# A change to a kernel

A Trainium2 kernel in raw Bass. Each change is traced through the code before it is run; then its result is given, and at the end why.

## The inputs

From the reference program:

~~~python
D_MODEL = 1024
BATCH = 1
SEQ = 256
DEPTH = 2
N_MIXERS = 3
D_PLE = 256
NORM_EPS = 1e-6
Q_BLOCK = 128
NEG_INF = -1e30
MLA_HEADS = 16
MLA_Q_RANK = 384
MLA_KV_RANK = 256
MLA_NOPE = 64
MLA_ROPE = 32
MLA_V = 64
ROPE_THETA = 10000.0
DIL_PATTERNS = ((128, 1), (512, 4), (2048, 16))
DIL_GROUPS = len(DIL_PATTERNS)
DIL_HEADS = 16
DIL_HEAD_DIM = 64
REL_BUCKETS = 32
REL_MAX_DIST = 2048
FOX_HEADS = 16
FOX_HEAD_DIM = 64
D_FF = -(-8 * D_MODEL // (3 * 256)) * 256
HEAD_DIM = 64
N_MIX_HEADS = D_MODEL // HEAD_DIM
CONV_WIDTH = D_MODEL // 4
CONV_GROUPS = CONV_WIDTH // HEAD_DIM
RET_HEADS = (N_MIX_HEADS - CONV_GROUPS) // 2
MOBA_HEADS = N_MIX_HEADS - CONV_GROUPS - RET_HEADS
RET_WIDTH = RET_HEADS * HEAD_DIM
MOBA_WIDTH = MOBA_HEADS * HEAD_DIM
IN_COLS = 4 * RET_WIDTH + 3 * MOBA_WIDTH + 3 * CONV_WIDTH
CONV_K = 3
RET_CHUNK = 128
MOBA_BLOCK = 256
MOBA_TOPK = 3
MOBA_Q_CHUNK = 16
REL_MAX_DIST_2 = 128
ROPE_BASE = 10000.0
DN_ALPHA = (2.0 * DEPTH) ** 0.25
def setup_inputs(seed=0):
    out = dict(first_inputs(seed))
    for name, value in second_inputs(seed + 1).items():
        if name != "x":
            out[name + "_2"] = value
    return out
def setup_inputs(seed=0):
    import zlib
    import numpy as np
    out = dict(_drawn_inputs(seed))
    spreads = {}
    factors = {'rel_bias_2': 4.709}
    for name, (base, spread) in spreads.items():
        noise = np.random.default_rng([zlib.crc32(name.encode()), seed]).standard_normal(out[name].shape)
        drawn = base * np.exp(spread * noise) if base else spread * noise
        out[name] = jnp.asarray(drawn.astype(out[name].dtype))
    for name, factor in factors.items():
        out[name] = (out[name] * factor).astype(out[name].dtype)
    return out
~~~

## The kernel

This version passes the check below. Parts that the changes do not touch are left out, as marked.

~~~python
from contextlib import ExitStack, contextmanager
import math
import numpy as np
import concourse.bass as bass
from concourse import mybir
F32 = mybir.dt.float32
F32R = mybir.dt.float32r
I32 = mybir.dt.int32
BF16 = mybir.dt.bfloat16
ALU = mybir.AluOpType
ACT = mybir.ActivationFunctionType
AX = mybir.AxisListType
P = 128
SEQ = 256
TB = SEQ // P
D = 1024
KT = D // P
D_FF = 2816
FT = D_FF // P
BANK = 512
W = 2048
SLOTS = 6
GROUP = 6
LEAD = 4
HOLD = 3
LANES = 3
MLA_Q, MLA_KV, NOPE, ROPE, MLA_V = 384, 256, 64, 32, 64
MLA_A = MLA_Q + MLA_KV + ROPE
MLA_HD = NOPE + ROPE
MLA_GROUP = 4
MLA_STEPS = 16 // MLA_GROUP
DIL = ((128, 1), (512, 4), (2048, 16))
NG = len(DIL)
PAIRS = 8
HD = 64
RH = 6
RW = RH * HD
BUCKETS = 32
CAUSAL_W = P + 2 * P
SPAN = 3 * P
NEG = -1e30
RMS_EPS, LN_EPS = 1e-6, 1e-5
# ... lines 43 to 45 left out
PROJ_N, FFN_OUT_N = KT // 2, FT // 2
# ... lines 47 to 60 left out
CHUNKS = sum(n * len(ws) for _, n, ws in STAGES)
C_MLA_A = 0
PIECES = tuple((0, kt * BANK, BANK, kt) for kt in range(4)) + tuple((1, kt * BANK, BANK, kt) for kt in range(4)) + (
    (2, 0, 4 * (MLA_A - BANK), 0), (2, 4 * (MLA_A - BANK), 4 * (MLA_A - BANK), 4))
# ... lines 65 to 70 stand in the diff
C_L2 = C_TAIL1 + TAIL1
C_L3 = C_L2 + len(MIX2_WIDTHS) + TAIL2
FIRST = (C_TAIL0, C_TAIL1, C_L2 + len(MIX2_WIDTHS), C_L3 + len(MIX2_WIDTHS))
C_WO = FIRST
C_IN = tuple(c + PROJ_N for c in FIRST)
C_OUT = tuple(c + FT for c in C_IN)
# ... lines 77 to 83 stand in the diff
TURN_HALVES = tuple((n + 3) // 4 for n in TURN_TILES)
TURN_BANKS = tuple(TB * n for n in TURN_HALVES)
BANKS_BEFORE = tuple(sum(TURN_BANKS[:t]) for t in range(len(TURN_TILES)))
TURN_AT = {T_MLA_C: (0, 1, 2, 7), T_PLE0: (2, 3, 4, 5), T_FFN0: (7, 0, 1, 2), T_DIL: (0, 1, 2, 3), T_FFN1: (5, 6, 7, 2),
# ... lines 88 to 91 left out
PAIRS_AT = ((4, 5), (6, 7), (2, 3))
# ... lines 93 to 99 left out
PAIRED = tuple(FT - BEGUN[t] for t in T_FFN)
# ... lines 101 to 103 left out
GAINED = (T_MLA, T_MLA_C, T_FFN0, T_DIL, T_FFN1)
# ... lines 105 to 108 left out
def turn_parts(t, tb):
    for k in range(TURN_HALVES[t]):
        b = tb * TURN_HALVES[t] + k
        yield b, turn_at(t)[b], range(4 * k, min(4 * k + 4, TURN_TILES[t]))
# ... lines 113 to 116 left out
def rows_before(t):
# ... lines 118 to 124 stand in the diff
    bias_tiles = nc.dram_tensor("bias_tiles", [heads_all, P, 2 * P], F32, kind="Internal").ap()
    ctx = ExitStack()
    with ctx:
        def sb(name, shape, dt=F32, at=ctx):
            return at.enter_context(nc.sbuf_tensor(name, shape, dt))
        def sem(name):
            return ctx.enter_context(nc.semaphore(name))
        with ExitStack() as part:
            raw = sb("raw", [P, SLOTS, W], F32, part)
        w_lo = sb("w_lo", [P, SLOTS, W], F32R)
        w_hi = sb("w_hi", [P, SLOTS, W], F32R)
        h = sb("h", [P, TB, D])
        t1 = sb("t1", [P, TB, D])
        xt_both = sb("xt_both", [P, 2, KT, SEQ], F32R)
        xt_hi, xt_lo = xt_both[:, 0], xt_both[:, 1]
        ot_hi = sb("ot_hi", [P, KT, SEQ], F32R)
        ot_lo = sb("ot_lo", [P, KT, SEQ], F32R)
        p_raw = sb("p_raw", [P, 2, 2, SEQ])
        gbuf = sb("gbuf", [P, 2, D])
        ident = sb("ident", [P, P])
        mask = sb("mask", [P, CAUSAL_W])
        gains = sb("gains", [P, len(GAINED), KT])
        fconv = sb("fconv", [P, 2, FT, 3])
        mconv = sb("mconv", [P, 2, 2, 3])
        rcos = sb("rcos", [P, TB, HD // 2])
        rsin = sb("rsin", [P, TB, HD // 2])
        pos_i = sb("pos_i", [P, TB], I32)
        pos_f = sb("pos_f", [P, TB])
        inv_f = sb("inv_f", [P, ROPE // 2])
        cos_p = sb("cos_p", [P, TB, ROPE // 2])
        sin_p = sb("sin_p", [P, TB, ROPE // 2])
        stat = sb("stat", [P, 3 * TB])
        bn6 = sb("bn6", [P, TB, 2, 6])
        mv = sb("mv", [P, TB, 2])
        var = sb("var", [P, 2 * RH])
        rstd = sb("rstd", [P, 2 * RH])
        newton = sb("newton", [P, 2 * RH])
        nhalf = sb("nhalf", [P, 2 * RH])
# ... lines 163 to 175 left out
        with ExitStack() as part:
# ... lines 177 to 179 left out
            a_rows = sb("a_rows", [P, TB, MLA_A], F32, part)
            k_rot = sb("k_rot", [P, TB, ROPE], F32, part)
# ... lines 182 to 199 left out
        with ExitStack() as part:
# ... lines 201 to 204 left out
            mqk = sb("mqk", [P, RH // 2, 2, SEQ], F32, part)
# ... lines 206 to 211 stand in the diff
        cv = lanes[:, :, :, :].rearrange("p a l t -> p (a l t)")[:, 0:4 * SEQ].rearrange("p (b f t) -> p b f t", b=2, f=2)
        def by_head(a, k):
            return a.rearrange("p (h k) -> p h k", k=k)
        psum = ctx.enter_context(nc.psum_tensor("psum", [P, 8, BANK], F32))
        flat = psum[:, :, :].rearrange("p b n -> p (b n)")
        logits = psum[:, 2:2 + RH, 0:CAUSAL_W]
        near, far = slice(0, P), slice(P, CAUSAL_W)
        ret_stats = psum[:, 2, RW:RW + 6 * RH].rearrange("p (k n) -> p k n", n=2 * RH)
# ... lines 220 to 225 stand in the diff
        landed = [sem(f"landed{s}") for s in range(SLOTS)]
        piece_in = [sem(f"piece{k}_in") for k in range(len(PIECES))]
        piece_hi = sem("piece_hi")
        piece_lo = sem("piece_lo")
# ... lines 230 to 232 left out
        chunk_used = sem("chunk_used")
# ... lines 234 to 239 stand in the diff
        bias_src_in = sem("bias_src_in")
# ... lines 241 to 254 left out
        r_ready = sem("r_ready")
        r_turned = sem("r_turned")
        ra_ready = sem("ra_ready")
# ... lines 258 to 261 left out
        h_squared = sem("h_squared")
# ... lines 263 to 270 left out
        a_copied = sem("a_copied")
        ang_ready = sem("ang_ready")
        sincos = sem("sincos")
# ... lines 274 to 331 left out
        dve_step = sem("dve_step")
# ... lines 333 to 335 left out
        def _(sp):
            def load_x(tb):
                sp.dma_start(h[:, tb, :], x[tb * P:(tb + 1) * P, :]).then_inc(x_in[tb], 16)
            def stream(name, i, u, c):
                width = STAGE_WIDTHS[name][u]
                off = sum(STAGE_WIDTHS[name][:u])
                if c >= SLOTS:
                    sp.wait_ge(chunk_used, c - SLOTS + 1)
                src = weights[name][i, :, off:off + width]
                sp.dma_start(raw[:, c % SLOTS, 0:width], src).then_inc(landed[c % SLOTS], 16)
# ... lines 346 to 368 stand in the diff
                    for u in range(len(widths)):
                        if c == C_ROWS:
                            sp.wait_ge(brow_out, NG + 1)
                            for g in range(NG + 1):
# ... lines 373 to 379 stand in the diff
                    cols = slice(half * BANK, (half + 1) * BANK)
                    sp.wait_ge(rows_ready, rows_of(len(TURN_TILES), tb, half))
                    sp.dma_start(out[tb * P:(tb + 1) * P, cols], h[:, tb, cols]).then_inc(stored, 16)
            sp.wait_ge(stored, 16 * 2 * TB)
        @block.gpsimd
        def _(pool):
            for k, (c, at, n, _) in enumerate(PIECES):
                cols = slice(at, at + n)
                pool.wait_ge(piece_hi, k + 1)
                nc.gpsimd.tensor_tensor(w_lo[:, c, cols], raw[:, c, cols], w_hi[:, c, cols].bitcast(F32),
                                        ALU.subtract).then_inc(piece_lo, 1)
            for c in range(C_MLA, CHUNKS):
                s, width = c % SLOTS, WIDTHS[c]
                pool.wait_ge(hi_split, c + 1 - C_MLA)
                nc.gpsimd.tensor_tensor(w_lo[:, s, 0:width], raw[:, s, 0:width], w_hi[:, s, 0:width].bitcast(F32),
                                        ALU.subtract).then_inc(lo_split, 1)
        @block.tensor
        def _(pe):
            def mm(dst, lhsT, rhs, start, stop):
                return nc.tensor.matmul(dst, lhsT, rhs, start=start, stop=stop)
            def split_x(dst, x_hi, x_lo, hi, lo, start, stop):
                mm(dst, x_hi, hi, start, False)
                mm(dst, x_hi, lo, False, False)
                return mm(dst, x_lo, hi, False, stop)
# ... lines 404 to 407 left out
            def chunk(c, cols):
                if c >= C_MLA:
                    pe.wait_ge(lo_split, c + 1 - C_MLA)
                s = c % SLOTS
                n = W // cols
                return (w_hi[:, s, 0:n * cols].rearrange("p (k n) -> p k n", n=cols),
                        w_lo[:, s, 0:n * cols].rearrange("p (k n) -> p k n", n=cols))
            def arrive(t, tb, kt):
                if t is not None and kt % 4 == 0:
                    pe.wait_ge(xt_ready, BANKS_BEFORE[t] + tb * TURN_HALVES[t] + kt // 4 + 1)
            def rows_product(c, cols, kts, lhs, banks, first, last, t=None):
                hi, lo = chunk(c, cols)
# ... lines 420 to 436 left out
            def begin_tiles(t, c, then):
                held = BEGUN[t]
                def part(k, hi, lo, tb):
                    tok = slice(tb * P, (tb + 1) * P)
                    firsts, bank = ROWS_AT[t][0], ROWS_AT[t][tb][k]
                    if tb == 1 and bank in firsts:
                        pe.wait_ge(rows_copied, TB * BEGUN_BEFORE[t] + firsts.index(bank) + 1)
                    for kt in range(KT):
                        arrive(t, tb, kt)
                        ins = split_x(psum[:, bank, 0:2 * P], xt_hi[:, kt, tok], xt_lo[:, kt, tok],
                                      hi[:, kt, :], lo[:, kt, :], kt == 0, kt == KT - 1)
                    ins.then_inc(chunk_used if tb == 1 else rows_made, 1)
                views = []
                for k in range(held):
                    if k == held - 1:
                        turn_block(t, 1)
                    views.append(chunk(c + k, 2 * P))
                    part(k, *views[k], 0)
                def turn_back(k):
                    pe.wait_ge(rows_copied, TB * BEGUN_BEFORE[t] + held + k + 1)
                    for half in range(2):
                        for tb in range(TB):
                            at = half * SEQ + tb * P
                            ins = nc.tensor.transpose(psum[:, TURNED_AT[t][k], at:at + P],
                                                      first_rows[:, k, tb, half * P:(half + 1) * P], ident[:, :])
                    ins.then_inc(rows_turned, 1)
                for k in range(held):
                    part(k, *views[k], 1)
                    if k > 0:
                        turn_back(k - 1)
                then()
                turn_back(held - 1)
# ... lines 469 to 530 left out
            def wide_end(c, n, lhs, at, then, late, down=False, ready=lambda k: None):
# ... lines 532 to 541 left out
                for k, view in enumerate(views):
# ... lines 543 to 549 left out
                    ins.then_inc(chunk_used, 1)
            def turn_block(t, tb, src=h):
                turn_tiles(t, tb, src, True)
            def turn_tiles(t, tb, src, wait=False):
                for k, (b, bank, kts) in enumerate(turn_parts(t, tb)):
                    if wait:
                        pe.wait_ge(rows_ready, rows_of(t, tb, k))
                    for n, kt in enumerate(kts):
                        ins = nc.tensor.transpose(psum[:, bank, n * P:(n + 1) * P], src[:, tb, kt * P:(kt + 1) * P], ident[:, :])
                    ins.then_inc(turned, 1)
            def turn_r(count, t):
                pe.wait_ge(r_ready, count)
                for tb in range(TB):
                    ins = mm(psum[:, R_AT[t], tb * P:(tb + 1) * P], rstd[:, tb:tb + 1].to_broadcast([P, P]), ident[:, :], True, True)
                ins.then_inc(r_turned, 1)
            xt = (xt_hi, xt_lo)
            def ffn(l):
                t = T_FFN[l]
                held = BEGUN[t]
                def hidden_tile(u):
                    k = u - held
                    if k > 0:
                        pe.wait_ge(hidden_ready, l * FT + (1, held)[k - 1] if k < LANES else l * FT + u - LANES + 1)
# ... lines 573 to 579 stand in the diff
                    hidden_tile(u)
                for m in range(FFN_OUT_N - HOLD):
# ... lines 582 to 589 left out
            def wo_part(l, m):
                hi, lo = chunk(C_WO[l] + m, D)
                return lambda tb, midway=None: wide_block(tb, m, hi, lo, PROJ_N, ot, y_at("wo", l), False, midway)
            def ple(l, t, then):
# ... lines 594 to 599 left out
                gate3 = chunk(C_GATE[l] + 3, D)
                wide_block(0, 3, *gate3, PROJ_N, xt, gate_at).then_inc(gate0_ready, 1)
                pe.wait_ge(p_ready, l + 1)
                proj = chunk(C_PROJ[l], D)
                wide_block(0, 0, *proj, 1, ot, proj_at).then_inc(y0_ready, 1)
# ... lines 605 to 632 stand in the diff
            pe.wait_ge(a_copied, 1)
            turn_tiles(T_MLA_C, 0, a_rows)
# ... lines 635 to 637 left out
            pe.wait_ge(a_copied, TB)
# ... lines 639 to 811 left out
            def d_step(pair):
# ... lines 813 to 818 left out
                d_turn(pair, 1)
# ... lines 820 to 826 stand in the diff
            for pair in range(PAIRS - 1):
                d_step(pair)
            last = PAIRS - 1
            d_scores(last, 1)
            pe.wait_ge(d_ready, 2)
            pe.wait_ge(d_maxed, 4 * last + 1)
            wide_chunk(C_WO[1], 0, PROJ_N, ot, y_at("wo", 1), second=lambda: pe.wait_ge(d_maxed, 4 * last + 2))
# ... lines 834 to 844 left out
            wo1(1).then_inc(chunk_used, 1)
            wo2(1).then_inc(chunk_used, 1)
            turn_block(T_FFN1, 0)
            wo3(1).then_inc(chunk_used, 1)
            ffn(1)
            ple(1, T_PLE1, T_MIX2)
            for l in (2, 3):
# ... lines 852 to 856 left out
                def mix_part(k, hi, lo, tb):
                    b, half = divmod(k, 2)
                    arrive(t, tb, 4 * half)
                    tok = slice(tb * P, (tb + 1) * P)
# ... lines 861 to 945 left out
        def _(act):
# ... lines 947 to 956 left out
            def turn_hi_block(t, dst, tb):
                tok = slice(tb * P, (tb + 1) * P)
                for b, at, kts in turn_parts(t, tb):
                    act.wait_ge(turned, BANKS_BEFORE[t] + b + 1)
                    for n, kt in enumerate(kts):
                        src = psum[:, at, n * P:(n + 1) * P]
                        if t in GAINED:
                            ins = nc.scalar.activation(dst[:, kt, tok], src, ACT.Copy, scale=table_of(gains, GAINED, t, kt))
                    if t not in GAINED:
                        ins = nc.scalar.activation(dst[:, kts.start:kts.stop, tok],
                                                   psum[:, at, 0:len(kts) * P].rearrange("p (k t) -> p k t", t=P), ACT.Copy)
                    ins.then_inc(turned_hi, 1)
# ... lines 969 to 971 left out
            def h_squares(tb):
                squares(tb, h[:, tb, :], 2 * TB + tb).then_inc(h_squared, 1)
# ... lines 974 to 997 left out
            def copy_rows(t, tb, ks):
                for k in ks:
                    if tb == 0:
                        act.wait_ge(rows_made, BEGUN_BEFORE[t] + k + 1)
                    else:
                        act.wait_ge(chunk_used, FIRST_OF[t] + k + 1)
                    nc.scalar.activation(first_rows[:, k, tb, :], psum[:, ROWS_AT[t][tb][k], 0:2 * P],
                                         ACT.Copy).then_inc(rows_copied, 1)
            def load_gain(row, slot):
                act.dma_start(gbuf[:, slot, :], gain_rows[row:row + 1, :].to_broadcast([P, D])).then_inc(g_in[slot], 16)
            def ffn(l):
# ... lines 1009 to 1011 left out
                for u in range(FT):
                    if u >= held:
                        k = (u - held) % LANES
                        first = PAIRS_AT[k][0]
                        act.wait_ge(chunk_used, C_IN[l] + u + 1)
                        nc.scalar.activation(rest[:, k], psum[:, first:first + 2, SEQ:2 * SEQ], ACT.Copy).then_inc(rest_ready, 1)
# ... lines 1018 to 1020 left out
                    if u + 2 < BEGUN[T_FFN[l]]:
# ... lines 1022 to 1027 stand in the diff
                for m in range(1, FFN_OUT_N - 1):
                    ahead(C_OUT[l] + m, LEAD)
                last = C_OUT[l] + FFN_OUT_N - 1
                if l < 2:
                    border((T_PLE0, T_PLE1)[l], ("out", l), last, False)
# ... lines 1033 to 1038 left out
            def ple(l, then):
                for m in range(PROJ_N - 1):
                    ahead(C_GATE[l] + m, LEAD)
                for tb in range(TB):
                    if tb == 0:
                        act.wait_ge(gate0_ready, l + 1)
                    else:
                        ahead(C_GATE[l] + PROJ_N - 1, LEAD)
                        act.wait_ge(chunk_used, C_PROJ[l])
                    nc.scalar.activation(t1[:, tb, :], flat[:, 2 * tb * BANK:(2 * tb + 2) * BANK],
                                         ACT.Sigmoid).then_inc(sig_ready, 1)
                border(then, None, C_PROJ[l], then == T_DIL)
            pieces = [0]
            def hi_piece(count=1):
                for k in range(pieces[0], pieces[0] + count):
                    c, at, n, _ = PIECES[k]
# ... lines 1055 to 1069 stand in the diff
            ahead(C_MLA, 2)
            def a_squares(tb):
                act.wait_ge(a_copied, tb + 1)
                nc.scalar.activation(unused[tb][:, 0:MLA_Q], a_rows[:, tb, 0:MLA_Q], ACT.Square, scale=MLA_Q ** -0.5,
                                     accum_out=stat[:, tb:tb + 1])
                nc.scalar.activation(unused[tb][:, MLA_Q:MLA_Q + MLA_KV], a_rows[:, tb, MLA_Q:MLA_Q + MLA_KV],
                                     ACT.Square, scale=MLA_KV ** -0.5,
                                     accum_out=stat[:, TB + tb:TB + tb + 1]).then_inc(squared, 1)
# ... lines 1078 to 1091 stand in the diff
                turn_hi_block(T_MLA_C, xt_hi, tb)
            a_squares(1)
            def bias_copy(g):
                n, (bank, at) = 16 if g < NG else RH, BIAS_AT[g]
                act.wait_ge(bias_made, g + 1)
                nc.scalar.activation(brow[at:at + n, g, :], psum[at:at + n, bank, 0:SPAN], ACT.Copy).then_inc(brow_out, 1)
# ... lines 1098 to 1100 left out
            def mla_heads(at):
                c = C_MLA + 3 * at
                if at == 0:
                    ahead(c)
                    act.wait_ge(ra_ready, 1)
# ... lines 1106 to 1111 left out
                act.wait_ge(chunk_used, c + 1)
# ... lines 1113 to 1119 left out
                for tb in range(TB):
                    ins = nc.scalar.activation(k_rows[:, tb, :, 0:NOPE],
                                               psum[:, 5, tb * gk:(tb + 1) * gk].rearrange("p (h d) -> p h d", d=NOPE), ACT.Copy,
                                               scale=rstd[:, 6 + tb:7 + tb])
# ... lines 1124 to 1246 left out
            for u in range(6):
# ... lines 1248 to 1254 stand in the diff
            last = PAIRS - 1
            d_exp(last, 0)
            ahead(C_WO[1])
            d_exp(last, 1)
            d_pcopy(last, 0)
            d_out(last - 1)
# ... lines 1261 to 1270 left out
            for l in (2, 3):
# ... lines 1272 to 1278 left out
                for b in range(3):
# ... lines 1280 to 1283 left out
                    for tb in range(TB):
                        src = psum[:, b % 2 + 2 * tb, :]
# ... lines 1286 to 1335 left out
        def _(dve):
            v = nc.vector
            steps = [0, None, 0]
            def step(ins):
                steps[0] += 1
                ins.then_inc(dve_step, 1)
                dve.wait_ge(dve_step, steps[0] if steps[1] is None else steps[0] + steps[1] * steps[2])
# ... lines 1343 to 1371 left out
            def rsqrt_of(src, eps):
                rounds = [of_col(k) for k in src]
                for k in src:
                    ins = v.tensor_scalar(var[:, k:k + 1], src[k], eps, None, ALU.add)
                step(ins)
# ... lines 1377 to 1383 stand in the diff
            def rms_r():
                rms_rs[0] += 1
                dve.wait_ge(h_squared, TB * rms_rs[0])
                rsqrt_of({k: stat[:, 2 * TB + k:2 * TB + k + 1] for k in range(TB)}, RMS_EPS).then_inc(r_ready, 1)
# ... lines 1388 to 1390 left out
            def y_ready(y, tb):
                if tb == 0:
                    dve.wait_ge(y0_ready, YS.index(y) + 1)
                else:
                    dve.wait_ge(chunk_used, y_chunk(*y) + 1)
            def add_rms_y(y, slot, load, t):
                dve.wait_ge(g_in[slot], 16 * load)
                for tb in range(TB):
                    y_ready(y, tb)
                    rows = y_rows(y, tb)
                    def gain(half):
                        cols = slice(half * BANK, (half + 1) * BANK)
# ... lines 1403 to 1412 left out
                    for half in range(2):
                        cols = slice(half * BANK, (half + 1) * BANK)
# ... lines 1415 to 1417 left out
            def turn_lo_block(t, hi, lo, tb, hi_here=False):
                tok = slice(tb * P, (tb + 1) * P)
                for b, at, kts in turn_parts(t, tb):
                    if hi_here:
                        dve.wait_ge(turned, BANKS_BEFORE[t] + b + 1)
                        for n, kt in enumerate(kts):
                            ins = v.tensor_scalar(hi[:, kt, tok], psum[:, at, n * P:(n + 1) * P],
                                                  table_of(gains, GAINED, t, kt), None, ALU.mult)
                        ins.then_inc(turned_hi, 1)
                    dve.wait_ge(turned_hi, BANKS_BEFORE[t] + b + 1)
                    tiles = lambda a: a[:, kts.start:kts.stop, tok]
                    wide = lambda a: a[:, 0:len(kts) * P].rearrange("p (k t) -> p k t", t=P)
                    if t in GAINED:
                        for n, kt in enumerate(kts):
                            ins = v.scalar_tensor_tensor(lo[:, kt, tok], psum[:, at, n * P:(n + 1) * P],
                                                         table_of(gains, GAINED, t, kt),
                                                         hi[:, kt, tok].bitcast(F32), ALU.mult, ALU.subtract)
                    else:
                        ins = v.tensor_tensor(tiles(lo), wide(psum[:, at, :]), tiles(hi).bitcast(F32), ALU.subtract)
                    ins.then_inc(xt_ready, 1)
# ... lines 1438 to 1440 left out
            def ffn(l):
                t = T_FFN[l]
                held = BEGUN[t]
                def tile(u, i):
# ... lines 1445 to 1458 left out
                    else:
# ... lines 1460 to 1464 left out
                        v.scalar_tensor_tensor(s[:, 2:], g[:, 0:SEQ - 2], cw[0], s[:, 2:], ALU.mult,
                                               ALU.add).then_inc(conv_ready, 1)
                    dve.wait_ge(gate_ready, l * FT + j + 1)
                    hi = ht_hi[:, j, :] if i is None else ht_hi[:, bass.ds(j, 1), :].rearrange("p a t -> p (a t)")
                    lo = ht_lo[:, j, :] if i is None else ht_lo[:, bass.ds(j, 1), :].rearrange("p a t -> p (a t)")
                    step(v.tensor_tensor(up, up, gate[:, u % LANES, :], ALU.mult))
                    step(v.tensor_copy(hi, up))
                    v.tensor_tensor(lo, up, hi.bitcast(F32), ALU.subtract).then_inc(hidden_ready, 1)
                full = PAIRED[l] // LANES
                for u in range(held):
                    tile(u, None)
                with loop(full, LANES * (4 if l < 2 else 5)) as i:
                    for u in range(held, held + LANES):
                        tile(u, i)
# ... lines 1479 to 1484 stand in the diff
                for tb in range(TB):
                    dve.wait_ge(sig_ready, TB * l + tb + 1)
                    y_ready(("proj", l), tb)
                    rows = flat[:, (4 + 2 * tb) * BANK:(6 + 2 * tb) * BANK]
                    for half in range(2):
                        cols = slice(half * BANK, (half + 1) * BANK)
                        step(v.tensor_tensor(rows[:, cols], rows[:, cols], t1[:, tb, cols], ALU.mult))
                        v.tensor_tensor(h[:, tb, cols], rows[:, cols], h[:, tb, cols], ALU.add).then_inc(rows_ready, 1)
                    turn_lo_block(then, xt_hi, xt_lo, tb)
            def layer_norm(y, load, t=None):
                for tb in range(TB):
                    rows = y_rows(y, tb)
                    for half in range(2):
# ... lines 1498 to 1501 left out
                        cols = slice(half * BANK, (half + 1) * BANK)
# ... lines 1503 to 1514 left out
                    for half in range(2):
                        cols = slice(half * BANK, (half + 1) * BANK)
                        v.scalar_tensor_tensor(h[:, tb, cols], rows[:, cols], rstd[:, tb:tb + 1], gbuf[:, 1, cols],
                                               ALU.mult, ALU.add).then_inc(rows_ready, 1)
                    if t is not None:
                        turn_lo_block(t, xt_hi, xt_lo, tb)
            def rotate(x1, x2, cos, sin, tmp):
                v.tensor_tensor(tmp[0], x1, cos, ALU.mult)
                v.tensor_tensor(tmp[1], x2, sin, ALU.mult)
                v.tensor_tensor(tmp[2], x2, cos, ALU.mult)
# ... lines 1525 to 1536 stand in the diff
            c3 = float(np.float32(two_pi - c1 - c2))
            rounder = 1.5 * 2 ** 23
            turns, kept, size = [psum[:, 4, k * TB * ROPE // 2:(k + 1) * TB * ROPE // 2].rearrange("p (b f) -> p b f", b=TB)
                                 for k in range(3)]
            step(v.tensor_copy(pos_f[:, :], pos_i[:, :]))
# ... lines 1542 to 1550 left out
            step(v.tensor_tensor(size, kept, ang[:, 2], ALU.max))
            v.tensor_scalar(ang[:, 1], size, -1.0, math.pi / 2, ALU.mult, ALU.add).then_inc(ang_ready, 1)
# ... lines 1553 to 1560 stand in the diff
                step(v.tensor_tensor(w, w, half, ALU.mult))
                ins = v.scalar_tensor_tensor(y, w, 1.5, y, ALU.add, ALU.mult)
                if n < 2:
                    step(ins)
# ... lines 1565 to 1571 stand in the diff
            near4, far4 = slice(0, MLA_GROUP * P), slice(MLA_GROUP * P, MLA_GROUP * CAUSAL_W)
            def mla_rope(at):
# ... lines 1574 to 1578 left out
            def mla_kT(at, bank=5):
                dve.wait_ge(k_turned, at + 1)
                v.tensor_copy(kT[:, :, :].rearrange("p h t -> p (h t)"),
                              flat[0:MLA_HD, bank * BANK:(bank + 2) * BANK]).then_inc(k_ready, 1)
# ... lines 1583 to 1588 stand in the diff
                                                msk.unsqueeze(1).to_broadcast([P, MLA_GROUP, k]), ALU.mult, ALU.add))
                    v.tensor_reduce(of(nmax, qb), by_head(prob0[:, part], k), AX.X, ALU.max, negate=True).then_inc(maxed, 1)
# ... lines 1591 to 1593 left out
            def mla_out(at):
# ... lines 1595 to 1600 left out
                v.tensor_tensor(ot_lo[:, bass.ds(2 * at, 2), :].rearrange("p j t -> p (j t)"), psum[:, 7, :],
                                ot_hi[:, bass.ds(2 * at, 2), :].rearrange("p j t -> p (j t)").bitcast(F32),
                                ALU.subtract).then_inc(ot_ready, 1)
# ... lines 1604 to 1683 left out
            rms_r()
            r_rows(rb_ffn, 3, T_FFN1)
# ... lines 1686 to 1691 stand in the diff
                for part in range(2):
# ... lines 1693 to 1757 left out
                dve.wait_ge(chunk_used, c + 15)
                step(v.tensor_tensor(taken, taken, acc, ALU.mult))
                step(v.tensor_copy(ot_hi[:, 6:8, :], taken))
                v.tensor_tensor(ot_lo[:, 6:8, :], taken, ot_hi[:, 6:8, :].bitcast(F32), ALU.subtract).then_inc(cv_ready, 1)
                for tb in range(TB):
                    v.tensor_tensor(t1[:, tb, 0:RW], o_rows[:, tb], ret[:, tb, 3 * RW:], ALU.mult).then_inc(ret_gated, 1)
                dve.wait_ge(m_hi, n + 1)
                v.tensor_tensor(ot_lo[:, 3:6, :].rearrange("p j t -> p (j t)"), flat[:, 4 * BANK:4 * BANK + 3 * SEQ],
                                ot_hi[:, 3:6, :].rearrange("p j t -> p (j t)").bitcast(F32), ALU.subtract).then_inc(m_ready, 1)
                turn_lo((T_RET2, T_RET3)[n], ot_hi, ot_lo)
                layer_norm(("wo", l), 3 + 2 * n, T_FFN[l])
                ffn(l)
# ... lines 1770 to 1776 stand in the diff
    for g in range(NG + 1):
# ... lines 1778 to 1791 left out
def constants():
    q, k = np.arange(P)[:, None], np.arange(P)[None, :]
    tri = np.where(k <= q, 0.0, NEG).astype(np.float32)
    causal = np.concatenate([tri, np.zeros((P, P), np.float32), tri], axis=1)
# ... lines 1796 to 1798 left out
    decay = (np.concatenate([far[:, :, 0:P], far], axis=2) * HD ** -0.5).astype(np.float32)
# ... lines 1800 to 1811 left out
def pad(chunk, width=W):
    full = np.zeros((P, width), chunk.dtype)
# ... lines 1814 to 1817 left out
def paired(w, n, left, right, step=P):
# ... lines 1819 to 1831 left out
    out["w_mla_heads"] = [[tile(uq, range(0, 3), slice(i * nq, (i + 1) * nq)),
                           tile(uk, range(0, 2), slice(i * nk, (i + 1) * nk)),
                           tile(uv, range(0, 2), slice(i * nk, (i + 1) * nk))] for i in range(MLA_STEPS)]
# ... lines 1835 to 1841 left out
        at = lambda g, kind: (3 * g + kind) * D + i * P
# ... lines 1843 to 1856 left out
def kernel(**inputs):
# ... lines 1858 to 1860 left out
    feat = lambda g: g.reshape(-1, P).T
    ones = np.ones((P, KT), np.float32)
    norm_g = a["norm_g"]
    c_gain = np.concatenate([feat(a["mla_q_norm"][0]), feat(a["mla_kv_norm"][0]), ones[:, 0:3]], axis=1)
    by_turn = {T_MLA: feat(norm_g[0, 0]), T_MLA_C: c_gain, T_FFN0: feat(norm_g[0, 2]),
# ... lines 1866 to 1871 stand in the diff
    arrays["gain_rows"] = np.stack([norm_g[0, 1], norm_g[0, 3], norm_g[1, 1], norm_g[1, 3]] + [
        a[n][l] for l in range(2) for n in ("ln1_g_2", "ln1_b_2", "ln2_g_2", "ln2_b_2")])
    arrays["rel_table"] = a["rel_bias"]
    arrays["rel_table_2"] = a["rel_bias_2"]
    arrays["ffn_conv"] = np.ascontiguousarray(a["ffn_conv_w_2"].reshape(2, 3, FT, P).transpose(3, 0, 2, 1))
# ... lines 1877 to 1885 left out
    build(nc, weights=streams, out=out, **aps)
    got = run_bass_kernel_spmd(nc, [{**arrays, **weights}], core_ids=[0])
    return got.results[0]["out"].reshape(1, SEQ, D)
~~~

## The check

Each version is built for the chip and then run in the instruction-level simulator with its race detector on. The run must end, and the outputs must be finite and agree with the reference within bounds. A version can fail by a data race, a semaphore race, a deadlock, NaN or inf, wrong values, a read of memory that it has not written, or a refusal by the build. The simulator fills memory that was never written with NaN and refuses most reads of bytes that still belong to an earlier tile.

## Change 1, to the kernel above

~~~diff
--- before.py
+++ after.py
@@ -65,6 +65,7 @@
 C_MLA = 3
 C_ROWS = C_MLA + 3 + SLOTS
 K_FIRST_AT = 1
+WARM = 12
 C_TAIL0 = C_MLA + MLA_STEPS * 3
 C_DIL = C_TAIL0 + TAIL1
 C_TAIL1 = C_DIL + PAIRS * 6
@@ -77,7 +78,7 @@
 C_GATE = tuple(c + FFN_OUT_N for c in C_OUT[:2])
 C_PROJ = tuple(c + PROJ_N for c in C_GATE)
 C_MIX = (C_MLA_A, C_DIL, C_L2, C_L3)
-TURN_TILES = (8, 5, 8, 8, 8, 8, 8, 8, 3, 8, 8, 3, 8)
+TURN_TILES = (0, 5, 8, 8, 8, 8, 8, 8, 3, 8, 8, 3, 8)
 (T_MLA, T_MLA_C, T_FFN0, T_PLE0, T_DIL, T_FFN1, T_PLE1,
  T_MIX2, T_RET2, T_FFN2, T_MIX3, T_RET3, T_FFN3) = range(len(TURN_TILES))
 T_FFN = (T_FFN0, T_FFN1, T_FFN2, T_FFN3)
@@ -118,7 +119,7 @@
     return 2 * TB * sum(u not in (T_RET2, T_RET3) for u in range(T_FFN0, t))
 def rows_of(t, tb, half):
     return rows_before(t) + 2 * tb + half + 1
-def build(nc, x, pT, positions, inv_freq, gain_fm, gain_rows, onehot, rel_table, rel_table_2, causal, decay,
+def build(nc, x, xT, pT, positions, inv_freq, gain_fm, gain_rows, onehot, rel_table, rel_table_2, causal, decay,
           ret_cos, ret_sin, ffn_conv, mix_conv, identity, weights, out):
     heads_all = NG * 16 + RH
     bias_rows = nc.dram_tensor("bias_rows", [heads_all, SPAN], F32, kind="Internal").ap()
@@ -206,6 +207,7 @@
             mvr = sb("mvr", [P, TB, RH, HD], F32, part)
             mbias = sb("mbias", [P, RH, CAUSAL_W], F32, part)
         probT2 = mbias[:, :, :].rearrange("p h k -> p (h k)").rearrange("p (j q) -> p j q", q=P)
+        x_cols = t1[:, :, :].rearrange("p b f -> p (b f)").rearrange("p (k t) -> p k t", t=SEQ)
         first_rows = t1[:, :, :].rearrange("p b f -> p (b f)").rearrange("p (k b f) -> p k b f", b=TB, f=2 * P)
         gate, conv = lanes[:, 0], lanes[:, 1]
         d_rest = lanes[:, :, :, :].rearrange("p a l t -> p (a l t)").rearrange("p (u h t) -> p u h t", h=2, t=SEQ)
@@ -220,6 +222,7 @@
         def y_rows(y, tb):
             return flat[:, y_at(*y)[tb] * BANK:y_at(*y)[tb] * BANK + D]
         staging = (gate, conv)
+        warm = ot_hi[:, 0:2, :].rearrange("p k t -> p (k t)")
         unused = [s.rearrange("p a t -> p (a t)").bitcast(BF16)[:, 0:D] for s in staging]
         def table_of(tab, turns, t, kt):
             return tab[:, turns.index(t), kt:kt + 1]
@@ -234,6 +237,12 @@
         const_in = sem("const_in")
         p_in = sem("p_in")
         x_in = [sem(f"x{tb}_in") for tb in range(TB)]
+        xT_in = [sem(f"xT{k}_in") for k in range(KT // 2)]
+        x_hi_ready = sem("x_hi_ready")
+        x_lo_ready = sem("x_lo_ready")
+        warm_set = sem("warm_set")
+        ang_in = sem("ang_in")
+        mask_in = sem("mask_in")
         ident_in = sem("ident_in")
         gains_in = sem("gains_in")
         g_in = [sem("g0_in"), sem("g1_in")]
@@ -346,23 +355,26 @@
             def load_piece(k):
                 c, at, n, _ = PIECES[k]
                 sp.dma_start(raw[:, c, at:at + n], weights["w_mla_a"][0, :, c * W + at:c * W + at + n]).then_inc(piece_in[k], 16)
-            load_x(0)
+            sp.dma_start(gains[:, :, :], gain_fm).then_inc(gains_in, 16)
+            for k in range(KT // 2):
+                sp.dma_start(x_cols[:, 2 * k:2 * k + 2, :], xT[:, 2 * k:2 * k + 2, :]).then_inc(xT_in[k], 16)
+                load_piece(2 * k)
+                load_piece(2 * k + 1)
+            for k in range(KT, len(PIECES)):
+                load_piece(k)
             sp.dma_start(ident[:, :], identity).then_inc(ident_in, 16)
-            sp.dma_start(gains[:, :, :], gain_fm).then_inc(gains_in, 16)
-            load_piece(0)
-            load_piece(1)
-            load_x(1)
-            for k in range(2, len(PIECES)):
-                load_piece(k)
-            for dst, src in ((inv_f[:, :], inv_freq), (pos_i[:, :], positions), (mask[:, :], causal),
-                             (fconv[:, :, :, :], ffn_conv), (mconv[:, :, :, :], mix_conv),
-                             (rcos[:, :, :], ret_cos), (rsin[:, :, :], ret_sin)):
-                sp.dma_start(dst, src).then_inc(const_in, 16)
-            sp.dma_start(p_raw[:, :, :, :], pT).then_inc(p_in, 16)
+            for tb in range(TB):
+                load_x(tb)
+            sp.dma_start(inv_f[:, :], inv_freq).then_inc(ang_in, 16)
+            sp.dma_start(pos_i[:, :], positions).then_inc(ang_in, 16)
+            stream("w_mla_heads", 0, 0, C_MLA)
             sp.dma_start(oneh[:, :, :], onehot).then_inc(bias_src_in, 16)
             sp.wait_ge(table_set, 1)
             sp.dma_start(table[0:BUCKETS, 0:NG * 16], rel_table).then_inc(bias_src_in, 16)
             sp.dma_start(table[0:BUCKETS, NG * 16:], rel_table_2).then_inc(bias_src_in, 16)
+            stream("w_mla_heads", 0, 1, C_MLA + 1)
+            stream("w_mla_heads", 0, 2, C_MLA + 2)
+            sp.dma_start(mask[:, :], causal).then_inc(mask_in, 16)
             c = C_MLA
             for name, n, widths in STAGES[1:]:
                 for i in range(n):
@@ -373,7 +385,13 @@
                                 rows = 16 if g < NG else RH
                                 at = BIAS_AT[g][1]
                                 sp.dma_start(bias_rows[16 * g:16 * g + rows, :], brow[at:at + rows, g, :]).then_inc(rows_stored, 16)
-                        stream(name, i, u, c)
+                        if c >= C_MLA + 3:
+                            stream(name, i, u, c)
+                        if c == C_ROWS - 1:
+                            for dst, src in ((fconv[:, :, :, :], ffn_conv), (mconv[:, :, :, :], mix_conv),
+                                             (rcos[:, :, :], ret_cos), (rsin[:, :, :], ret_sin)):
+                                sp.dma_start(dst, src).then_inc(const_in, 16)
+                            sp.dma_start(p_raw[:, :, :, :], pT).then_inc(p_in, 16)
                         c += 1
             for tb in range(TB):
                 for half in range(2):
@@ -573,7 +591,7 @@
                     paired_product(C_IN[l] + u, PAIRS_AT[k % LANES])
                 def then():
                     if l < 2:
-                        turn_r((2, 4)[l], t)
+                        turn_r((1, 3)[l], t)
                     hidden_tile(held)
                 begin_tiles(t, C_IN[l], then)
                 for u in range(held + 1, FT):
@@ -605,28 +623,41 @@
                 wide_block(1, 3, *gate3, PROJ_N, xt, gate_at).then_inc(chunk_used, 1)
                 turn_block(then, 0)
                 wide_block(1, 0, *proj, 1, ot, proj_at).then_inc(chunk_used, 1)
-            def piece(k):
-                return lambda kt: pe.wait_ge(piece_lo, 1 + max(p for p, (c, _, _, first) in enumerate(PIECES) if c == k and first <= kt))
-            def a_product(c, cols, kts, at, first, last):
-                hi, lo = chunk(c, cols)
-                arrived = piece(c)
+            def a_first(kt):
+                pe.wait_ge(x_lo_ready, kt + 1)
+                pe.wait_ge(piece_hi, kt + 1)
+                c, at, n, _ = PIECES[kt]
+                cols, start, stop = slice(at, at + n), kt == 0, kt == KT - 1
+                hi, lo = w_hi[:, c, cols], w_lo[:, c, cols]
                 for tb in range(TB):
                     tok = slice(tb * P, (tb + 1) * P)
-                    for j, kt in enumerate(kts):
-                        arrived(j)
-                        arrive(T_MLA, tb, kt)
-                        ins = split_x(psum[:, at[tb], 0:cols], xt_hi[:, kt, tok], xt_lo[:, kt, tok], hi[:, j, :], lo[:, j, :],
-                                      first and j == 0, last and j == len(kts) - 1)
-                    if tb == 0 and c == 2:
+                    mm(psum[:, 2 * tb, :], xt_hi[:, kt, tok], hi, start, False)
+                    mm(psum[:, 2 * tb, :], xt_lo[:, kt, tok], hi, False, False)
+                pe.wait_ge(piece_lo, kt + 1)
+                for tb in range(TB):
+                    ins = mm(psum[:, 2 * tb, :], xt_hi[:, kt, tb * P:(tb + 1) * P], lo, False, stop)
+                if kt % 4 == 3:
+                    ins.then_inc(chunk_used, 1)
+            def a_rest():
+                n = MLA_A - BANK
+                hi, lo = chunk(2, n)
+                for tb in range(TB):
+                    tok = slice(tb * P, (tb + 1) * P)
+                    for kt in range(KT):
+                        if tb == 0 and kt % 4 == 0:
+                            pe.wait_ge(piece_lo, KT + kt // 4 + 1)
+                        ins = split_x(psum[:, 2 * tb + 1, 0:n], xt_hi[:, kt, tok], xt_lo[:, kt, tok], hi[:, kt, :], lo[:, kt, :],
+                                      kt == 0, kt == KT - 1)
+                    if tb == 0:
                         ins.then_inc(a0_ready, 1)
                 ins.then_inc(chunk_used, 1)
+            pe.wait_ge(warm_set, 1)
+            for _ in range(WARM):
+                mm(psum[:, 3, :], warm[:, 0:P], warm, True, True)
+            for kt in range(KT):
+                a_first(kt)
+            a_rest()
             pe.wait_ge(ident_in, 16)
-            for tb in range(TB):
-                pe.wait_ge(x_in[tb], 16)
-                turn_tiles(T_MLA, tb, h)
-            for half in range(2):
-                a_product(half, BANK, range(4 * half, 4 * half + 4), (0, 2), half == 0, half == 1)
-            a_product(2, MLA_A - BANK, range(KT), (1, 3), True, True)
             def bias(g):
                 n, (bank, at) = 16 if g < NG else RH, BIAS_AT[g]
                 mm(psum[at:at + n, bank, 0:SPAN], table[:, 16 * g:16 * g + n], oneh[:, g, :], True, True).then_inc(bias_made, 1)
@@ -820,7 +851,7 @@
                 for n in range(3):
                     d_values(n, nxt)
                 d_values_sum(pair, par)
-            begin_tiles(T_DIL, C_DIL, lambda: turn_r(3, T_DIL))
+            begin_tiles(T_DIL, C_DIL, lambda: turn_r(2, T_DIL))
             d_tiles(2, 0)
             for n in range(3):
                 d_values(n, 0)
@@ -1022,6 +1053,7 @@
                         copy_rows(T_FFN[l], 1, [u + 2])
                     ahead(C_IN[l] + u + 1, LEAD)
                 if l < 2:
+                    act.wait_ge(p_in, 16)
                     nc.scalar.activation(ot_hi[:, 0:2, :], p_raw[:, l], ACT.Copy).then_inc(p_hi_ready, 1)
                 else:
                     load_norm(2 * (l - 2) + 1)
@@ -1055,15 +1087,17 @@
                     act.wait_ge(piece_in[k], 16)
                     nc.scalar.activation(w_hi[:, c, at:at + n], raw[:, c, at:at + n], ACT.Copy).then_inc(piece_hi, 1)
                 pieces[0] += count
-            act.wait_ge(x_in[0], 16)
-            h_squares(0)
-            hi_piece()
             act.wait_ge(gains_in, 16)
-            turn_hi_block(T_MLA, xt_hi, 0)
-            hi_piece()
-            act.wait_ge(x_in[1], 16)
-            h_squares(1)
-            hi_piece(8)
+            for kt in range(KT):
+                if kt % 2 == 0:
+                    act.wait_ge(xT_in[kt // 2], 16)
+                nc.scalar.activation(xt_hi[:, kt, :], x_cols[:, kt, :], ACT.Copy,
+                                     scale=table_of(gains, GAINED, T_MLA, kt)).then_inc(x_hi_ready, 1)
+                hi_piece()
+            hi_piece(2)
+            for tb in range(TB):
+                act.wait_ge(x_in[tb], 16)
+                h_squares(tb)
             ahead(C_MLA)
             load_gain(0, 0)
             load_gain(1, 1)
@@ -1078,14 +1112,13 @@
             act.wait_ge(ang_ready, 1)
             nc.scalar.activation(sin_p[:, :, :], ang[:, 0], ACT.Sin)
             nc.scalar.activation(cos_p[:, :, :], ang[:, 1], ACT.Sin).then_inc(sincos, 1)
-            act.wait_ge(r_ready, 1)
             for tb in range(TB):
                 if tb == 0:
                     act.wait_ge(a0_ready, 1)
                 else:
                     act.wait_ge(chunk_used, 3)
-                nc.scalar.activation(a_rows[:, tb, :], flat[:, 2 * tb * BANK:2 * tb * BANK + MLA_A], ACT.Copy,
-                                     scale=rstd[:, tb:tb + 1]).then_inc(a_copied, 1)
+                nc.scalar.activation(a_rows[:, tb, :], flat[:, 2 * tb * BANK:2 * tb * BANK + MLA_A],
+                                     ACT.Copy).then_inc(a_copied, 1)
                 if tb == 0:
                     a_squares(0)
             for tb in range(TB):
@@ -1248,7 +1281,7 @@
                 d_chunk(u, 0)
                 if u == 2:
                     d_rest_copy(2, 0)
-            act.wait_ge(r_ready, 3)
+            act.wait_ge(r_ready, 2)
             d_copy(0)
             for pair in range(PAIRS - 1):
                 d_step(pair)
@@ -1377,7 +1410,7 @@
                 step(rsqrt_begin(rounds))
                 return rsqrt_end(rounds)
             squares = [0]
-            rms_rs = [0]
+            rms_rs = [1]
             def sums_ready():
                 squares[0] += 1
                 dve.wait_ge(squared, squares[0])
@@ -1479,6 +1512,7 @@
                 for u in range(held + full * LANES, FT):
                     tile(u, None)
                 if l < 2:
+                    dve.wait_ge(p_in, 16)
                     dve.wait_ge(p_hi_ready, l + 1)
                     v.tensor_tensor(ot_lo[:, 0:2, :], p_raw[:, l], ot_hi[:, 0:2, :].bitcast(F32), ALU.subtract).then_inc(p_ready, 1)
             def ple(l, then):
@@ -1525,12 +1559,17 @@
                 step(v.tensor_tensor(tmp[3], x1, sin, ALU.mult))
                 v.tensor_tensor(x1, tmp[0], tmp[1], ALU.subtract)
                 return v.tensor_tensor(x2, tmp[2], tmp[3], ALU.add)
+            v.memset(warm.bitcast(F32), 0.0).then_inc(warm_set, 1)
             v.memset(table[:, :], 1.0).then_inc(table_set, 1)
             dve.wait_ge(gains_in, 16)
-            turn_lo_block(T_MLA, xt_hi, xt_lo, 0)
-            turn_lo_block(T_MLA, xt_hi, xt_lo, 1, True)
-            rms_r()
-            dve.wait_ge(const_in, 16 * CONSTS)
+            for kt in range(KT):
+                if kt % 2 == 0:
+                    dve.wait_ge(xT_in[kt // 2], 16)
+                full = psum[:, 4 + kt % 4, kt // 4 * SEQ:kt // 4 * SEQ + SEQ]
+                step(v.tensor_scalar(full, x_cols[:, kt, :], table_of(gains, GAINED, T_MLA, kt), None, ALU.mult))
+                dve.wait_ge(x_hi_ready, kt + 1)
+                v.tensor_tensor(xt_lo[:, kt, :], full, xt_hi[:, kt, :].bitcast(F32), ALU.subtract).then_inc(x_lo_ready, 1)
+            dve.wait_ge(ang_in, 32)
             two_pi = 2 * math.pi
             c1 = 6.28125
             c2 = float(np.float32(np.round((two_pi - c1) * 2 ** 20) / 2 ** 20))
@@ -1553,8 +1592,13 @@
             turn_lo(T_MLA_C, xt_hi, xt_lo)
             sums_ready()
             sums_ready()
-            a, y, half, w = [k[:, 4:4 + 2 * TB] for k in (var, rstd, nhalf, newton)]
-            step(v.tensor_scalar(a, stat[:, 0:2 * TB], RMS_EPS, None, ALU.add))
+            dve.wait_ge(h_squared, TB)
+            a, y, half, w = [k[:, 4:4 + 3 * TB] for k in (var, rstd, nhalf, newton)]
+            step(v.tensor_scalar(a[:, 2 * TB:], stat[:, 2 * TB:3 * TB], RMS_EPS, None, ALU.add))
+            for k in range(2):
+                ins = v.scalar_tensor_tensor(a[:, k * TB:(k + 1) * TB], a[:, 2 * TB:], RMS_EPS, stat[:, k * TB:(k + 1) * TB],
+                                             ALU.mult, ALU.add)
+            step(ins)
             step(rsqrt_begin([(a, y, half, w)]))
             for n in range(3):
                 step(v.tensor_tensor(w, y, y, ALU.mult))
@@ -1565,7 +1609,10 @@
             ins.then_inc(ra_ready, 1)
             dve.wait_ge(sincos, 1)
             half = ROPE // 2
-            step(v.tensor_copy(k_rot[:, :, :], a_rows[:, :, MLA_Q + MLA_KV:]))
+            dve.wait_ge(ra_ready, 1)
+            for tb in range(TB):
+                ins = v.tensor_scalar(k_rot[:, tb, :], a_rows[:, tb, MLA_Q + MLA_KV:], rstd[:, 8 + tb:9 + tb], None, ALU.mult)
+            step(ins)
             step(rotate(k_rot[:, :, 0:half], k_rot[:, :, half:], cos_p[:, :, :], sin_p[:, :, :],
                         [rtmp[:, k, :, 0, :] for k in range(4)]))
             v.tensor_copy(k_rows[:, :, :, NOPE:], k_rot[:, :, :].unsqueeze(2).to_broadcast([P, TB, MLA_GROUP, ROPE])).then_inc(k_roped, 1)
@@ -1583,6 +1630,7 @@
             def mla_softmax(at):
                 parts = ((near4, psum[:, 0, :], mask[:, 0:P], P), (far4, flat[:, BANK:3 * BANK], mask[:, P:], SEQ))
                 of = lambda tile, qb: tile[:, qb * MLA_GROUP:(qb + 1) * MLA_GROUP]
+                dve.wait_ge(mask_in, 16)
                 for qb, (part, src, msk, k) in enumerate(parts):
                     dve.wait_ge(scored, 2 * at + qb + 1)
                     step(v.scalar_tensor_tensor(by_head(prob0[:, part], k), by_head(src, k), MLA_HD ** -0.5,
@@ -1686,6 +1734,7 @@
             ffn(1)
             add_rms_y(("out", 1), 1, 2, T_PLE1)
             ple(1, T_MIX2)
+            dve.wait_ge(const_in, 16 * CONSTS)
             for l in (2, 3):
                 n = l - 2
                 c = C_MIX[l]
@@ -1770,7 +1819,7 @@
                 layer_norm(("out", l), 4 + 2 * n, T_MIX3 if l == 2 else None)
 STAGE_WIDTHS = {name: ws for name, _, ws in STAGES}
 WIDTHS = [w for _, n, ws in STAGES for _ in range(n) for w in ws]
-CONSTS = 7
+CONSTS = 4
 def bucket_rows():
     d = (2 * P - 1 - np.arange(SPAN)).astype(np.int64)
     rows = np.zeros((BUCKETS + 1, NG + 1, SPAN), np.float32)
@@ -1866,6 +1915,7 @@
                T_DIL: feat(norm_g[1, 0]), T_FFN1: feat(norm_g[1, 2])}
     arrays = constants()
     arrays["x"] = a["x"][0]
+    arrays["xT"] = np.ascontiguousarray(a["x"][0].T.reshape(KT, P, SEQ).transpose(1, 0, 2))
     arrays["pT"] = np.ascontiguousarray(a["p"][:, 0].transpose(0, 2, 1).reshape(2, 2, P, SEQ).transpose(2, 0, 1, 3))
     arrays["positions"] = np.ascontiguousarray(a["positions"][0].reshape(TB, P).T)
     arrays["gain_fm"] = np.stack([by_turn[t] for t in GAINED], axis=1)
~~~

### Trace

1. The hunks, in order.
- Constants: `WARM = 12`; `TURN_TILES[0]` goes from 8 to 0, which moves every `BANKS_BEFORE` entry.
- `build` gains `xT`; `x_cols` is a view of `t1`; `warm` is a view of `ot_hi[:, 0:2]`; nine semaphores are added.
- SP: new load order; the chunks 3 to 5 are hoisted; the four constants and `p_raw` go after chunk 11.
- PE: `turn_r` counts fall by one; `a_product` becomes `a_first`/`a_rest` on banks 0, 2, 1, 3; warm matmuls use bank 3.
- ACT: `xt_hi` comes from `x_cols`; `a_rows` is no longer scaled; `r_ready` 3 becomes 2; a `p_in` wait is added.
- DVE: `rms_rs = [1]`; memset of `warm`; `xt_lo` through banks 4 to 7; a six-column rsqrt; `k_rot` scaled; waits on `ang_in`, `mask_in`, `const_in`, `p_in`.
- Host: `CONSTS = 4`; array `xT`.

2. Turn counters. `TURN_HALVES[0]` = (0+3)//4 = 0, so T_MLA contributes no banks and `BANKS_BEFORE[T_MLA_C]` is 0 instead of 4. `turned`, `turned_hi` and `xt_ready` are all indexed by `BANKS_BEFORE[t] + ...`, and all twelve old T_MLA increments (four per semaphore) are gone with `turn_tiles(T_MLA...)`, `turn_hi_block(T_MLA...)` and `turn_lo_block(T_MLA...)`. Every printed wait shifts alike. `rows_before` starts at T_FFN0 and does not move. The body of `turn_at` is left out.

3. `r_ready` counts. The first `rms_r` is gone. The remaining ones give 1 (FFN0), 2 (DIL), 3 (FFN1). The waits are `(1, 3)[l]`, `turn_r(2, T_DIL)` and `act.wait_ge(r_ready, 2)`, and the old wait for 1 before `a_rows` is removed. In `rms_r`, `rms_rs` becomes 2 at the first call and waits `h_squared` for 4; the two initial `h_squares` gave 2. Consistent.

4. SP order and a possible deadlock. Chunks 3, 4, 5 go to slots 3, 4, 5 with no wait, since `c >= SLOTS` is false; pieces use slots 0 to 2. The only wait before them is `table_set`, which DVE gives after two memsets with no wait. In the main loop c = 3, 4, 5 is skipped, c = 6 waits `chunk_used` 1. `C_ROWS` = 12, so the constants follow c = 11, which waits `chunk_used` 6, reached at the end of the first MLA step's products. Does that step need a constant from the late batch? It needs `mask`, issued before the loop with its own `mask_in`, plus `inv_f` and `pos_i` under `ang_in`. No cycle.

5. Counts of DMA semaphores. `ang_in` gets 2×16 and is awaited at 32. `const_in` gets 4×16 and `CONSTS` is 4. Each `xT_in[k]` has one DMA. Only totals are awaited, so the Trainium skill's DMA warning on partial counts does not bite. `fconv`, `mconv`, `rcos`, `rsin` belong to layers 2 and 3; DVE waits before `for l in (2, 3)`. `ffn` for l < 2 would take `fconv` only in a left-out branch; the tensor has two layers for the two `_2` layers. `p_raw` is read by ACT and DVE, each after `p_in`.

6. `x_cols`. `t1` has 2×1024 = 2048 elements per partition, and 8×256 = 2048. SP writes pairs 2k, 2k+1; ACT and DVE each wait `xT_in[kt // 2]` at even kt. Host layout: (1024, 256) to (8, 128, 256) to (128, 8, 256), feature kt·128+p at [p, kt]; `feat` uses the same order. Could `first_rows` in `t1` overwrite unread bytes? ACT writes that only after FFN0 matmuls, which follow DVE's and ACT's whole MLA.

7. `xt_lo` by hand. kt = 0: DVE writes bank 4 cols 0:256, `step` waits, then `x_hi_ready` 1, then the subtraction with one PSUM input and one SBUF input, legal on VectorE. kt = 3: bank 7 cols 0:256. kt = 4: bank 4 cols 256:512. kt = 7: bank 7 cols 256:512. Meanwhile PE writes 0, 2, 3 only, and ACT writes SBUF. Banks 5 to 7 next belong to PE in `bias` or `turn` (bank 7); PE has waited `x_lo_ready` 8 by then. The angle work in bank 4 comes later on DVE, behind `step` waits that cover the earlier accesses to the bank. `BIAS_AT` is left out, but the angle work is ordered before `bias` through `ang_ready` on ACT and `a_copied` on PE, in the passing kernel too, and neither its bank nor that relation is altered.

8. `a_first`. kt = 0: `x_lo_ready` 1, `piece_hi` 1, piece 0 at slot 0 cols 0:512; starts banks 0 and 2; then `piece_lo` 1 and the third product. Is `xt_hi` covered? `x_lo_ready` follows DVE's wait on `x_hi_ready`. kt = 3 increments `chunk_used` to 1 after the last read of slot 0; kt = 4 takes piece 4 in slot 1; kt = 7 stops both banks and gives 2. One group per bank, `start` only once in each, so `first_mm` clears no rival bits. `hi_piece()` supplies one piece per kt; piece 0 does not depend on later PE work.

9. `a_rest`. n = 160; `chunk(2, 160)` gives 12 tiles, 8 used. Pieces 8 and 9 need `piece_lo` 9 and 10; tb = 0 waits at kt 0 and 4, and tb = 1 follows on the same queue. Banks 1 and 3; `a0_ready` at tb 0, `chunk_used` 3 at the end. ACT reads `flat` 0:672 after `a0_ready` and 1024:1696 after `chunk_used` 3. PE's next writes to banks 0 and 1 wait `a_copied` 1, and tb 1's wait `a_copied` 2. ACT overwrites `xt_hi` for T_MLA_C only after `chunk_used` 3, so `a_rest` has finished reading.

10. Warm matmuls. `memset(warm.bitcast(F32), 0.0)` fills all 512 columns before `warm_set`. The output is 512 fp32, one bank, and bank 3 is restarted in `a_rest` on PE itself. Does the builder insist on an f32r-typed producer for these operands? The bytes are written as F32 and read as F32R; the Trainium skill does not say. Left open. Later `ot_hi` writers follow PE products that come after the warm loop.

11. The algebra. Unscaled rows have mean square s; the reference has r²·s + eps inside the root, then a factor r. r/sqrt(r²s+eps) = 1/sqrt(s + eps/r²), and 1/r² = mean(x²) + eps. The code sets a[4:6] of the slice to stat + eps, then `a * RMS_EPS + stat`. That matches. Slices 4:10 fit in 2·RH = 12 columns. `stat[:, 4:6]` is ready under `h_squared` 2. The step before the two dependent instructions waits for completion.

12. `k_rot` formerly copied already r-scaled rows; it now multiplies by `rstd[:, 8+tb]`, which is r, after a wait on `ra_ready`. The q and kv columns go on to `rstd[:, 4..7]`, whose `6+tb` use is printed. Reading `a_rows` on DVE is ordered by `squared`, issued by ACT after `a_copied`.

13. `h`. It is now first read by ACT after `x_in[tb]`; DVE learns of it through `h_squared`; PE no longer transposes it early. `ident_in` is awaited before the first remaining transpose.

14. Weighing. No printed line leaves a count, buffer or bank unordered, and the algebra closes. The riskiest new access is the PSUM scratch in banks 4 to 7, closed by `pe.wait_ge(x_lo_ready, kt + 1)`. The residual doubt is the F32 memset feeding an F32R matmul, plus left-out readers of the constants. The forecast is a pass.

Verdict before the run: it passes the check (chance of passing: 77 in 100).

### Result

The version passed the check. It also gave the right result on a Trainium2 chip.

## Why change 1 passed

A near version failed with a data race:

~~~text
RaceCondition: Single-core race (core 0)
READ(rstd) without proper synchronization with prior op WRITE(rstd) which is DVE instruction #56, but this READ is only synchronized with DVE instructions through #55.
Prior Instruction I-11777 : DVE TensorScalarPtr wait:S[dve_step]>=31 out=[dt.float32@rstd_set+4:[[12, 128], [1, 6]]] in=[dt.float32@newton_set+4:[[12, 128], [1, 6]], 1.5, dt.float32@rstd_set+4:[[12, 128], [1, 6]]] op0=AluOpType.add reverse0=False op1=AluOpType.mult reverse1=False apply_transpose=False is_tensor_scalar_addr=False is_scalar_tensor_tensor=True is_tensor_tensor_scan=False negate_second_output=False  update:S[ra_ready]++1
[cut]
~~~

From that version to this one:

~~~diff
--- before.py
+++ after.py
@@ -1610,4 +1610,5 @@
             dve.wait_ge(sincos, 1)
             half = ROPE // 2
+            dve.wait_ge(ra_ready, 1)
             for tb in range(TB):
                 ins = v.tensor_scalar(k_rot[:, tb, :], a_rows[:, tb, MLA_Q + MLA_KV:], rstd[:, 8 + tb:9 + tb], None, ALU.mult)
~~~

The change moves the factor r from the copy of `a_rows` to the rotary key: DVE now computes `k_rot` from `a_rows` times `rstd[:, 8 + tb:9 + tb]`. Those columns come from the last instruction of the six-column rsqrt, the one that ends with `ins.then_inc(ra_ready, 1)`. It is not followed by `step`, so no `dve_step` wait covers it. The line that keeps the read right is `dve.wait_ge(ra_ready, 1)` before the `k_rot` loop.

The near version differs by that line alone. Its message names the write: a DVE instruction with `out` at `rstd_set+4`, six columns (4 to 9), `update:S[ra_ready]++1`, DVE instruction #56, while the read is synchronized only through #55. The message as cut does not print the reader. In the printed code the first DVE read of `rstd` after that write is the first `v.tensor_scalar(k_rot...)`, which takes column 8, and the added wait stands directly before that loop. The intervening `dve.wait_ge(sincos, 1)` waits on ACT's sine and cosine, and says nothing of the rsqrt.

The rule is in a skill page as well as the message: consecutive VectorE instructions need a semaphore for a read-after-write, and a `[P,1]` statistic used as the next op's scalar operand was measured stale on trn2. The near version on a chip: not run.

The trace in hindsight. The forecast was right. Step 12 decided it in passing: it noted the multiply "after a wait on `ra_ready`", without saying that this wait is the only order between two DVE instructions. Step 14 instead named the PSUM scratch in banks 4 to 7 as the riskiest access; the near version's run shows the `rstd` read breaking when its one wait is removed.

Step 1 overstates one thing: `TURN_TILES[0]` does not move every `BANKS_BEFORE` entry, since entry 0 is an empty sum and stays 0; every later entry falls by 4, as step 2 uses. Recounted: 4 + 3·TB = 10 within 12 columns, `h_squared` 4 at the first remaining `rms_r`, `C_ROWS` 12.

The pass and the right chip result settle the doubt of step 10 over the F32 memset feeding F32R matmuls, for this kernel. Steps 2, 5, 7 and 10 rested partly on left-out lines or unstated rules.

To carry over. When a change makes a VectorE instruction read a per-partition scalar that an earlier VectorE instruction wrote, check that a wait on the semaphore of the writer or of a later VectorE compute instruction, or an explicit drain, stands between them, since queue order does not cover it, nor does a wait on another engine's semaphore unless that engine has itself waited for an increment that covers the writer.
